# A change to a kernel

A Trainium2 kernel in raw Bass. Each change is traced through the code before it is run; then its result is given, and at the end why.

## The inputs

From the reference program:

~~~python
D_MODEL = 1024
BATCH = 1
SEQ = 1024
DEPTH = 1
DEC_BATCH = 1
DEC_SEQ = 256
PAST_LEN = 128
D_MIX = D_MODEL
HY_WIDTH = D_MIX // 2
HY_STREAMS = 3
SHORT_CONV = 3
FILT_BANDS = 16
FILT_EMB = 1 + 2 * FILT_BANDS
FILT_HIDDEN = 64
DECAY_TARGET = 1e-2
FAST_DECAY_PCT = 0.3
SLOW_DECAY_PCT = 1.5
N_HEADS = 8
QK_NOPE = 64
QK_ROPE = 32
QK_DIM = QK_NOPE + QK_ROPE
V_DIM = 64
MLA_WIDTH = N_HEADS * V_DIM
Q_LORA = 256
KV_LORA = 128
ROPE_THETA = 10000.0
Q_BLOCK = 128
D_FF = 4 * D_MODEL
PLE_DIM = 256
EPS = 1e-6
IN_COLS = HY_STREAMS * HY_WIDTH + Q_LORA + KV_LORA + QK_ROPE
kernel_name = "hymba_hyena_mla_encoder"
F32 = jnp.float32
~~~

The reference program's inputs, by name, type and shape:

~~~text
x_prompt: float32 [1, 1024, 1024]
x_sample: float32 [1, 256, 1024]
p_prompt: float32 [1, 1, 1024, 256]
p_sample: float32 [1, 1, 256, 256]
attn_norm_w: float32 [1, 1024]
w_in: float32 [1, 1024, 1952]
conv_w: float32 [1, 3, 1536]
conv_b: float32 [1, 1536]
filt_w1: float32 [1, 33, 64]
filt_b1: float32 [1, 64]
filt_freq: float32 [1, 64]
filt_w2: float32 [1, 64, 64]
filt_b2: float32 [1, 64]
filt_w3: float32 [1, 64, 1024]
filt_bias: float32 [1, 512]
q_a_norm_w: float32 [1, 256]
w_q_b: float32 [1, 256, 768]
kv_a_norm_w: float32 [1, 128]
w_kv_b: float32 [1, 128, 1024]
q_norm_w: float32 [1, 96]
k_norm_w: float32 [1, 96]
hy_out_norm_w: float32 [1, 512]
mla_out_norm_w: float32 [1, 512]
w_out: float32 [1, 1024, 1024]
mlp_norm_w: float32 [1, 1024]
w_mlp1: float32 [1, 1024, 4096]
w_mlp2: float32 [1, 4096, 1024]
w_ple_gate: float32 [1, 1024, 1024]
w_ple_proj: float32 [1, 256, 1024]
ple_norm_w: float32 [1, 1024]
~~~

## The kernel

This version passes the check below. Parts that the changes do not touch are left out, as marked.

~~~python
import math
from contextlib import ExitStack
import numpy as np
import concourse.bass as bass
from concourse import mybir
F32 = mybir.dt.float32
F32R = mybir.dt.float32r
ALU = mybir.AluOpType
ACT = mybir.ActivationFunctionType
AX = mybir.AxisListType
P = 128
D = 1024
LP, LS = 1024, 256
T = LP + LS
KD = D // P
# ... lines 16 to 19 left out
BANK = 512
# ... lines 21 to 31 left out
B_IN = 0
B_ATT = B_IN + 16
# ... lines 34 to 39 stand in the diff
J_IN = 0
J_ATT = J_IN + 16
J_HY = J_ATT
J_MLA = J_HY + 8
J_MLP = J_MLA + 8
J_PLE = J_MLP + NPROD
J_GATE = J_PLE + 8
# ... lines 47 to 54 stand in the diff
          ("kr_norm", 1), ("filt_b1", 1), ("filt_freq", 1), ("filt_b2", 1), ("eps", 1)]
PCOL, _n = {}, 0
# ... lines 57 to 76 left out
        self.before, self.per = self.start + self.count, per
# ... lines 78 to 81 left out
def build(nc, A, OUT):
    with ExitStack() as ctx:
# ... lines 84 to 91 left out
        TB, GB = 4 * T, 4 * BANK
# ... lines 93 to 104 left out
        root = at("root", 20, R4 + 8 * TB)
        rinv = at("rinv", 20, R4 + 8 * TB + 96)
        gmax = at("gmax", 4, R4 + 8 * TB + 192)
        ones, ident = con[:, 0:P], con[:, P:2 * P]
# ... lines 109 to 111 left out
        def tok(t, k):
            return t[:, k * T:(k + 1) * T]
        def par(name, k=0):
            return prm[:, PCOL[name] + k:PCOL[name] + k + 1]
        SMALL = R4 + 8 * TB
# ... lines 117 to 121 left out
        kvrow = at("kvrow", P, SMALL + 832, parts=10)
# ... lines 123 to 196 left out
        dsq, dss, drc, dt = [at(n, T, R3 + k * TB) for k, n in enumerate(["dsq", "dss", "drc", "dt"])]
        X = at("X", KD * T, R4)
# ... lines 199 to 201 left out
        tiles = {}
# ... lines 203 to 206 left out
        HALF = T // 2
        def raw(name, h=None):
            t = tiles[name][0]
            return t[:, :] if h is None else t[:, h * HALF:(h + 1) * HALF]
        def hi_of(name):
            return tiles[name][1][:, 0:HALF]
        def lo_of(name):
            return tiles[name][1][:, HALF:T]
# ... lines 215 to 221 stand in the diff
        parts = [("H4", "H5"), ("H6", "H7")]
        wraw = [wst[1], wst[0], at("wraw2", 1024, R3)]
        s3_, s2_ = raw("X6")[:, 0:BANK], raw("X6")[:, BANK:2 * BANK]
        s1_, s4_ = raw("X7")[:, 0:BANK], raw("X7")[:, BANK:2 * BANK]
# ... lines 226 to 230 left out
        w2tmp = [raw("H6")[:, 0:BANK], raw("H6")[:, BANK:2 * BANK]]
        w2a = [wst[1], wraw[2], wst[0], tiles["H7"][0]]
        w2b = [at(f"w2b{p}", 1024, R3 + 4096 * (p + 1)) for p in range(4)]
        HH = [tok(XH, 4 + k) for k in range(4)]
        HL = [tok(XL, 4 + k) for k in range(4)]
# ... lines 236 to 241 stand in the diff
            return ps[:, s:s + T]
        def bank(k, n=BANK):
            return ps[:, k * BANK:k * BANK + n]
# ... lines 245 to 254 left out
        mm_done, acc_free = sem("mm_done"), sem("acc_free")
# ... lines 256 to 263 left out
        x_in = [sem(f"x_in{k}") for k in range(KD)]
# ... lines 265 to 271 left out
        kv_sq, kv_var, kvf_ready, rows_out, kvb_in = [
            sem(n) for n in ("kv_sq", "kv_var", "kvf_ready", "rows_out", "kvb_in")]
        lat_n, lat_hi, lat_lo, lat_out, latr_out, lq_out = [
            sem(n) for n in ("lat_n", "lat_hi", "lat_lo", "lat_out", "latr_out", "lq_out")]
        lq_sq, lq_ev, epsq_ready, ys_out, y_in, gated = [
            sem(n) for n in ("lq_sq", "lq_ev", "epsq_ready", "ys_out", "y_in", "gated")]
# ... lines 278 to 282 left out
        kp_mm, kp_ev, kss_mm, kss_ev, kinvt_ready, turned, rows_ready = [
            sem(n) for n in ("kp_mm", "kp_ev", "kss_mm", "kss_ev", "kinvt_ready", "turned", "rows_ready")]
# ... lines 285 to 291 left out
        diag_ready, mix_add = sem("diag_ready"), sem("mix_add")
        side_mm, side_free, res_ready = sem("side_mm"), sem("side_free"), sem("res_ready")
# ... lines 294 to 298 left out
        x_scaled = sem("x_scaled")
        n_sq, n_sum, n_rt, n_hi, n_lo = [sem(n) for n in ("n_sq", "n_sum", "n_rt", "n_hi", "n_lo")]
        h_v, h_hi, h_lo = sem("h_v"), sem("h_hi"), sem("h_lo")
        pp_sq, sig_used, y_done, y_out = sem("pp_sq"), sem("sig_used"), sem("y_done"), sem("y_out")
        p1_read, P1_READ = spec_ev, GROUPS
# ... lines 304 to 309 stand in the diff
        block = ctx.enter_context(nc.Block())
        def first_source(kk, c):
            tile, h = {B11: (T1, 0), B21: (B22, 0), T3: (T1, 1), T2: (T4, 0), T4: (T4, 1), T1: (T1, 1), B22: (B22, 1)}[c]
            return raw(combo[tile][kk], h)
# ... lines 314 to 377 left out
        def _(sp):
# ... lines 379 to 540 left out
            for k in range(3):
                sp.wait_ge(n_sq, k + 1)
                sp.wait_ge(n_lo, k + 1)
                sp.dma_start(tok(X, k), tok(A["xT"], k)).then_inc(x_in[k], 16)
            sp.wait_ge(rows_ready, 3)
            sp.dma_start(A["hyd"].rearrange("a (t p) -> (a t) p", p=P), hyf[:, :]).then_inc(rows_out, 16)
            sp.wait_ge(rows_out, 48)
            sp.wait_ge(c_f, 48)
            sp.dma_start(rhy[:, :], A["hyd"].broadcast_to([P, T])).then_inc(kscale_in[2], 16)
            sp.wait_ge(n_lo, CT)
            sp.wait_ge(n_sq, CT)
            sp.dma_start(tok(X, 3), tok(A["xT"], 3)).then_inc(x_in[3], 16)
# ... lines 553 to 555 left out
            for k in range(CT, KD):
                sp.dma_start(tok(X, k), tok(A["xT"], k)).then_inc(x_in[k], 16)
            sp.wait_ge(rows_ready, 4)
            sp.dma_start(A["kid"].rearrange("h (t p) -> (h t) p", p=P), fact[:, :]).then_inc(rows_out, 16)
            sp.wait_ge(rows_out, 64)
# ... lines 561 to 566 left out
            def store_x(j):
                sp.wait_ge(acc_free, J_MLA + j + 1)
                m = MORD[j]
                sp.dma_start(A["xd"][m], tok(X, m)).then_inc(x_in[m], 16)
            def load_w1(b):
                n = (b - 3) // 2
                if b >= 3:
                    sp.wait_ge(s_add, S_ADD + 4 * n + (3 if b % 2 == 0 else 4))
                    sp.wait_ge(w_lo, weight_lo(7 * n + (4 if b % 2 == 0 else 2)))
                sp.dma_start(wraw[b % 3][:, :], A["wm"][b]).then_inc(mw_in[b % 3], 16)
            def store_hidden(n, at_, tile, h, f):
                sp.wait_ge(h_hi, 4 * n + at_)
                sp.dma_start(A["hd"][f][:, h * HALF:(h + 1) * HALF], raw(*tile)).then_inc(h_out[n % 2], 16)
# ... lines 580 to 582 left out
            load_w1(0)
            for j in range(2, 4):
                store_x(j)
            sp.wait_ge(w_lo, B_OUT + 8)
# ... lines 587 to 594 stand in the diff
                                 A["hd"][8 * c + 2 * k + kind // 2][:, kind % 2 * HALF:(kind % 2 + 1) * HALF]
# ... lines 596 to 599 left out
            def load_sum(g):
                for p in range(4):
                    m, h = (p, g) if g < 2 else (4 + p, 3 - g)
                    sp.dma_start(tok(X, m)[:, h * HALF:(h + 1) * HALF], A["xd"][m][:, h * HALF:(h + 1) * HALF]
# ... lines 604 to 610 stand in the diff
                    sp.wait_ge(h_out[1], H_OUT + 64 * 7)
# ... lines 612 to 621 left out
                    load_hidden(0, 3)
# ... lines 623 to 629 stand in the diff
                    for p in (2, 3):
# ... lines 631 to 635 left out
            for k in range(KD):
                sp.wait_ge(x_in[k], 48)
# ... lines 638 to 655 left out
            for k in range(2):
                sp.dma_start(pst[k][:, :], tok(A["pT"], k)).then_inc(pst_in, 16)
# ... lines 658 to 661 left out
            with sp.Fori(0, 7) as m:
                sp.wait_ge(y_done, m + 1)
                sp.dma_start(OUT[:, bass.ds(m * T, T)], X[:, bass.ds(m * T, T)]).then_inc(y_out, 16)
            for c, (o, n) in enumerate(TOKENS):
                sp.wait_ge(y_done, 8 + c)
                sp.dma_start(OUT[:, 7 * T + o:7 * T + o + n], X[:, 7 * T + o:7 * T + o + n]).then_inc(y_out, 16)
            sp.wait_ge(y_out, 16 * 10)
        @block.scalar
        def _(act):
            fn = nc.scalar.activation
            def split(b, free=None):
# ... lines 673 to 675 left out
                fn(wh[b % 2][:, :], wst[b % 2][:, :], ACT.Copy).then_inc(w_hi, 1)
            def split_att(b, free=None):
# ... lines 678 to 680 left out
                fn(wh[b % 2][:, 0:BANK], wst[b % 2][:, 0:BANK], ACT.Copy).then_inc(w_hi, 1)
            def x_hi_part(k):
                act.wait_ge(x_in[k], 16)
                fn(tok(XH, k), tok(xraw, k), ACT.Identity, scale=par("attn_norm", k)).then_inc(x_hi, 1)
            def token_sums(t):
                act.wait_ge(xt_in[t % 5], 16 * (t // 5 + 1))
                fn(xt[t % 5][:, :], xt[t % 5][:, :], ACT.Square, accum_out=xsum[:, t:t + 1]).then_inc(x_sum, 1)
# ... lines 688 to 911 left out
            def output_square(k):
# ... lines 913 to 918 left out
                ins.then_inc(n_sq, 1)
# ... lines 920 to 933 left out
            for n in range(TURNS * NH):
# ... lines 935 to 958 left out
                if n == 71:
                    act.wait_ge(turned, 3)
                    fn(hyf[:, :], bank(7, P)[0:10, :], ACT.Copy).then_inc(rows_ready, 1)
# ... lines 962 to 970 left out
            def mixer_hi(k):
                act.wait_ge(om_scaled, k + 1)
                for c, o, n in SEG:
                    q = k * TZ + c
# ... lines 975 to 981 stand in the diff
            fn(fact[:, :], bank(7, P)[0:80, :], ACT.Copy).then_inc(rows_ready, 1)
# ... lines 983 to 987 left out
            def x_part(k):
                fn(xh[k], tok(X, k), ACT.Copy).then_inc(n_hi, 1)
            def scale_x(j):
                m, kk = MORD[j], j // 2
                act.wait_ge(acc_free, J_MLA + j + 1)
# ... lines 993 to 1006 stand in the diff
                    act.wait_ge(n_lo, KD + COUNT[kk, {T4: T2, T1: B11, B22: B21}[c]])
                elif kk == 3:
                    act.wait_ge(mm_done, J_MLA + KD)
                fn(hi_of(combo[c][kk]), first_source(kk, c), ACT.Copy).then_inc(n_hi, 1)
            def weight_hi(i):
                if i < 2:
                    act.wait_ge(mm_done, J_MLA + 6)
                elif i < 4:
                    act.wait_ge(mm_done, J_MLA + 8)
                else:
                    act.wait_ge(mm_done, product_done(i - 4))
                if i < 112:
                    n, q = i // 7, i % 7
                    if q in (0, 2):
                        act.wait_ge(*w1_loaded(2 * n))
                    elif q == 4:
                        act.wait_ge(*w1_loaded(2 * n + 1))
                    else:
                        act.wait_ge(s_add, S_ADD + 4 * n + {3: 1, 1: 2, 5: 3, 6: 4}[q])
                    f1, f2 = wraw[2 * n % 3], wraw[(2 * n + 1) % 3]
                    src = [f1[:, 0:BANK], s2_, f1[:, BANK:1024], s3_, f2[:, BANK:1024], s1_, s4_][q]
                else:
                    c, q, p = (i - 112) // 28, (i - 112) % 28 // 4, i % 4
                    if q < 2:
                        act.wait_ge(*w2_loaded(c, p, False))
                    elif q == 4:
                        act.wait_ge(*w2_loaded(c, p, True))
                    else:
                        act.wait_ge(s_add, second_sum(c, {2: 4 + 2 * p, 3: p, 5: 12 + p, 6: 5 + 2 * p}[q]))
                    f1, f2 = w2a[p], w2b[p]
                    src = [f1[:, 0:BANK], f1[:, BANK:1024], w2tmp[p % 2], f1[:, 0:BANK], f2[:, BANK:1024],
                           f2[:, 0:BANK], f1[:, BANK:1024]][q]
                fn(ring[i % 4][0][:, :], src, ACT.Copy).then_inc(w_hi, 1)
            def first_product_out(n):
# ... lines 1041 to 1046 stand in the diff
                fn(raw(*tile), raw(*tile), ACT.Square).then_inc(h_hi, 1)
            def second_hi(j, kk):
# ... lines 1049 to 1057 left out
                else:
                    act.wait_ge(t_add, second_added(c, {3: 0, 2: 1, 4: 2, 5: 3}[q], kk))
# ... lines 1060 to 1104 stand in the diff
                        second_hi(0, 2 * (i - 109) + kk)
            for i in range(112):
                if i == 0:
                    hidden_square(15, 4, (parts[1][0], 1))
                if i + 3 < 112:
                    weight_hi(112 + i + 3)
# ... lines 1111 to 1118 left out
                if i == 106:
# ... lines 1120 to 1122 left out
                    for k in range(2):
                        fn(xh[6 + k], pst[k][:, :], ACT.Copy).then_inc(h_hi, 1)
            split(B_PLE, (mm_done, product_done(222)))
            split(B_PLE + 1, (mm_done, product_done(223)))
            for m in range(KD):
                act.wait_ge(mm_done, J_PLE + m + 1)
# ... lines 1129 to 1136 stand in the diff
                    split(B_GATE + m // 4, (mm_done, J_PLE + m + 1))
                if m < 6:
# ... lines 1139 to 1141 left out
            for m in range(KD):
                j = J_GATE + m
                if m == 0:
                    side_root(1, D)
                act.wait_ge(mm_done, j + 1)
                act.wait_ge(acc_free, j - NPROD)
# ... lines 1148 to 1154 stand in the diff
                    for c, (o, n) in enumerate(TOKENS):
                        act.wait_ge(mm_done, j + 1 + c)
                        fn(dsq[:, o:o + n], acc(j + 1)[:, o:o + n], ACT.Sigmoid).then_inc(acc_free, 1)
# ... lines 1158 to 1160 left out
        def _(pool):
# ... lines 1162 to 1198 left out
            def first_weights(n, late):
                f1, f2 = wraw[2 * n % 3], wraw[(2 * n + 1) % 3]
                a11, a12, a21, a22 = f1[:, 0:BANK], f1[:, BANK:1024], f2[:, 0:BANK], f2[:, BANK:1024]
                if not late:
                    pool.wait_ge(*w1_loaded(2 * n))
                    pool.wait_ge(*w1_loaded(2 * n + 1))
                    if n:
                        pool.wait_ge(w_lo, weight_lo(7 * n - 7 + 3))
# ... lines 1207 to 1213 stand in the diff
                else:
                    if n:
# ... lines 1216 to 1222 stand in the diff
            first_weights(0, False)
# ... lines 1224 to 1227 left out
            def second_add(c, kind, kk):
                a, b = hid[kk]
                if kind == 0:
                    pool.wait_ge(h_in[1], H_IN + 64 * (c + 1))
                    pool.wait_ge(h_in[3], H_IN + 64 * (c + 1))
                    G.tensor_tensor(raw(a, 1), raw(b, 1), raw(a, 1), ALU.subtract).then_inc(t_add, 1)
                elif kind == 1:
                    pool.wait_ge(n_lo, operand_lo_done(28 * c + kk))
                    pool.wait_ge(t_add, second_added(c, 0, kk))
                    G.tensor_tensor(raw(a, 0), raw(a, 1), raw(a, 0), ALU.add).then_inc(t_add, 1)
                elif kind == 2:
                    pool.wait_ge(n_lo, operand_lo_done(28 * c + 4 + kk))
                    pool.wait_ge(t_add, second_added(c, 1, kk))
                    G.tensor_tensor(raw(b, 0), raw(b, 0), raw(a, 0), ALU.subtract).then_inc(t_add, 1)
                else:
                    pool.wait_ge(n_lo, operand_lo_done(28 * c + 8 + kk))
                    G.tensor_tensor(raw(a, 0), raw(b, 1), raw(a, 0), ALU.subtract).then_inc(t_add, 1)
            def second_weights(c, kind, p):
                f1, f2 = w2a[p], w2b[p]
                a11, a12, a21, a22 = f1[:, 0:BANK], f1[:, BANK:1024], f2[:, 0:BANK], f2[:, BANK:1024]
                at_ = 112 + 28 * c
                if kind == 3:
                    pool.wait_ge(*w2_loaded(c, p, True))
                    pool.wait_ge(w_lo, weight_lo(at_ + p))
                    G.tensor_tensor(a11, a11, a21, ALU.subtract).then_inc(s_add, 1)
                elif kind == 2:
                    if p >= 2:
                        pool.wait_ge(w_lo, weight_lo(at_ + 8 + p - 2))
                    elif c:
                        pool.wait_ge(w_lo, weight_lo(at_ - 28 + 8 + p + 2))
# ... lines 1258 to 1261 left out
                elif kind == 4:
                    pool.wait_ge(w_lo, weight_lo(at_ + 4 + p))
# ... lines 1264 to 1288 left out
        def _(dve):
# ... lines 1290 to 1299 left out
            def diagonal(d, col=0):
                st.settle()
                st.link(V.reciprocal(rinv[:, col:col + 10], root[:, col:col + 10]))
                for t in range(10):
                    scale(sub(d, t), ident, rinv[:, col + t:col + t + 1])
                tell(diag_ready)
# ... lines 1306 to 1312 left out
            def scale(o, a, c):
                st.did(V.tensor_scalar(o, a, c, None, ALU.mult))
            def tiles(t, k):
# ... lines 1316 to 1901 left out
            def output_scale(k):
                dve.wait_ge(hz_in[k], 48)
                for c, o, n in SEG:
                    q = slice(k * TZ + c, k * TZ + c + n)
# ... lines 1906 to 1915 stand in the diff
                j = J_HY + m
# ... lines 1917 to 1919 left out
                V.tensor_tensor(prod[m % 2][:, :], acc(j), rhy[:, :], ALU.mult).then_inc(acc_free, 1)
                dve.wait_ge(acc_free, j + 1)
                dve.wait_ge(x_in[m], 32)
                V.tensor_tensor(tok(X, m), tok(X, m), prod[m % 2][:, :], ALU.add).then_inc(res_ready, 1)
            def mla_residual(q):
# ... lines 1925 to 1927 left out
                V.tensor_tensor(tok(X, m), tok(X, m), acc(j), ALU.add).then_inc(acc_free, 1)
# ... lines 1929 to 1958 left out
            split(B_OUT + 5, (B_OUT + 1) % 2)
# ... lines 1960 to 1972 stand in the diff
                V.tensor_tensor(lo_of(name), first_source(kk, c), hi_of(name).bitcast(F32), ALU.subtract).then_inc(n_lo, 1)
            def first_add(kk, c):
                b11, b12 = raw(combo[T1][kk], 0), raw(combo[T1][kk], 1)
                b21, b22 = raw(combo[B22][kk], 0), raw(combo[B22][kk], 1)
# ... lines 1977 to 1982 stand in the diff
                    if name[0] == "X":
                        dve.wait_ge(x_in[int(name[1])], 48)
                    dve.wait_ge(t_add, added(kk, 0))
                    V.tensor_tensor(t2, b12, b11, ALU.add).then_inc(t_add, 1)
                elif c == T4:
                    dve.wait_ge(t_add, added(kk, 1))
                    V.tensor_tensor(t4, b21, t2, ALU.subtract).then_inc(t_add, 1)
                else:
                    dve.wait_ge(n_lo, KD + COUNT[kk, T3])
                    V.tensor_tensor(b12, b22, t2, ALU.subtract).then_inc(t_add, 1)
            def weight_low(i):
                if i < 112:
                    n, q = i // 7, i % 7
                    f1, f2 = wraw[2 * n % 3], wraw[(2 * n + 1) % 3]
                    src = [f1[:, 0:BANK], s2_, f1[:, BANK:1024], s3_, f2[:, BANK:1024], s1_, s4_][q]
                else:
                    q, p = (i - 112) % 28 // 4, i % 4
                    f1, f2 = w2a[p], w2b[p]
                    src = [f1[:, 0:BANK], f1[:, BANK:1024], w2tmp[p % 2], f1[:, 0:BANK], f2[:, BANK:1024],
                           f2[:, 0:BANK], f1[:, BANK:1024]][q]
                h, l = ring[i % 4]
                dve.wait_ge(w_hi, weight_lo(i))
                V.tensor_tensor(l[:, :], src, h[:, :].bitcast(F32), ALU.subtract).then_inc(w_lo, 1)
            def hidden_part(tile, h):
                V.scalar_tensor_tensor(raw(*tile), raw(*tile), 0.0, dss[:, h * HALF:(h + 1) * HALF], ALU.max, ALU.mult
                                       ).then_inc(h_v, 1)
            def product_out(i):
                n, q = i // 7, i % 7
                a, b = parts[n % 2]
                p1, u2, u3, c11 = raw(a, 0), raw(a, 1), raw(b, 0), raw(b, 1)
                done = PS_READ + 7 * n
                dve.wait_ge(mm_done, product_done(i))
                def add(to, term):
                    V.tensor_tensor(two(to), slot(i), two(term), ALU.add).then_inc(ps_read, 1)
                if q == 1:
# ... lines 2018 to 2026 stand in the diff
                    add(u3, u2)
                elif q == 4:
# ... lines 2029 to 2045 stand in the diff
                dve.wait_ge(n_hi, operand_lo_done(4 * j + kk))
                src = [raw(a, 0), raw(b, 0), raw(a, 0), raw(a, 1), raw(b, 0), raw(a, 0), raw(b, 1)][q]
                name = buf[j % 3][kk]
                V.tensor_tensor(lo_of(name), src, hi_of(name).bitcast(F32), ALU.subtract).then_inc(n_lo, 1)
            def output_sum(i):
# ... lines 2051 to 2053 left out
                x11, x12 = tok(X, p)[:, 0:HALF], tok(X, p)[:, HALF:T]
                x21, x22 = tok(X, 4 + p)[:, 0:HALF], tok(X, 4 + p)[:, HALF:T]
                s16 = raw(*first_sum[p])
                if i >= 4:
                    dve.wait_ge(ps_read, base + i - 3)
                if c == 0 and i == 0:
                    dve.wait_ge(n_lo, operand_lo_done(0))
                if c == 0 and q in (1, 3, 5):
                    for g in {1: (0,), 3: (2, 3), 5: (1,)}[q]:
                        dve.wait_ge(x_in[g], 48 + 64)
                def add(x):
                    return V.tensor_tensor(two(x), two(x), slot(112 + i), ALU.add)
                if q == 0:
                    if c:
                        add(s16)
# ... lines 2069 to 2075 left out
                elif q == 5:
# ... lines 2077 to 2080 left out
                if c == 3 and q in (2, 4, 5) or c == 0 and q == 1:
# ... lines 2082 to 2137 stand in the diff
            product_out(111)
            for i in range(112):
                if i:
                    output_sum(i - 1)
                if i + 3 < 112:
                    weight_low(112 + i + 3)
# ... lines 2144 to 2158 left out
            split(B_PLE, B_PLE % 2)
            dve.wait_ge(mm_done, product_done(223))
# ... lines 2161 to 2167 stand in the diff
                    x_part(m)
            for k in range(6, 8):
                x_part(k)
            dve.wait_ge(n_rt, 2)
            diagonal(drc)
            side_take(1, dss)
            for m in range(KD):
# ... lines 2175 to 2178 left out
                for c, (o, n) in enumerate(TOKENS if m == 7 else [(0, T)]):
                    dve.wait_ge(acc_free, J_GATE - NPROD + m + 1 + c)
                    V.tensor_tensor(dt[:, o:o + n], dt[:, o:o + n], dsq[:, o:o + n], ALU.mult).then_inc(sig_used, 1)
                    dve.wait_ge(sig_used, m + 1 + c)
                    V.tensor_tensor(tok(X, m)[:, o:o + n], tok(X, m)[:, o:o + n], dt[:, o:o + n], ALU.add).then_inc(y_done, 1)
# ... lines 2184 to 2186 left out
        def _(pe):
            mm = nc.tensor.matmul
# ... lines 2189 to 2197 left out
            def slot_ready(j):
                if j >= 2:
                    pe.wait_ge(acc_free, (j if j < J_PLE else j - NPROD) - 1)
# ... lines 2201 to 2555 left out
            def hyena_factor_turn():
                pe.wait_ge(norm_pow, 1)
                nc.tensor.transpose(bank(7, P)[0:10, :], hpow[:, :], ident).then_inc(turned, 1)
            def output_sums(k, half):
                pe.wait_ge(n_sq, CT + [1, 2, 4, 3][k])
                if k == 0 and half == 0:
                    pe.wait_ge(rows_ready, 3)
# ... lines 2563 to 2567 left out
            def output_factor_turn():
                pe.wait_ge(o_fac, 1)
                nc.tensor.transpose(bank(7, P)[0:80, :], fac[:, :], ident).then_inc(turned, 1)
            scores(0)
            scores(1)
            for n in range(TURNS * NH):
# ... lines 2574 to 2581 left out
                if n in (66, 67):
# ... lines 2583 to 2604 stand in the diff
                return {k: [f] for k, f in zip(at, steps) if k is not None}
# ... lines 2606 to 2621 left out
            def product(i, xs, waits=()):
# ... lines 2623 to 2625 left out
                for kk in range(4):
# ... lines 2627 to 2629 left out
                    for a, b in ((h, hi_of), (h, lo_of), (l, hi_of)):
                        for c in range(2):
                            ins = mm(out[:, c, :], a[:, w], two(b(xs[kk]))[:, c, :],
                                     start=kk == 0 and a is h and b is hi_of, stop=kk == 3 and a is l)
# ... lines 2634 to 2642 stand in the diff
                    pe.wait_ge(ps_read, PS_READ + u // 7 * 7 + (0, 1, 2, 3, 4, 6, 7)[u % 7])
# ... lines 2644 to 2653 stand in the diff
                    pe.wait_ge(ps_read, PS_READ + 105 + (3, 4, 6, 7)[i])
# ... lines 2655 to 2801 left out
def kernel(**inputs):
# ... lines 2803 to 2824 left out
    aps = {k: nc.dram_tensor(k, v.shape, F32, kind="ExternalInput").ap()
           for k, v in arrays.items()}
    for name in ("hz", "ys"):
        aps[name] = nc.dram_tensor(name, (CT, P, T), F32, kind="Internal").ap()
    aps["lat"] = nc.dram_tensor("lat", (3, P, T), F32, kind="Internal").ap()
    aps["lk"] = nc.dram_tensor("lk", (2, P, T), F32, kind="Internal").ap()
    aps["kvd"] = nc.dram_tensor("kvd", (1, T), F32, kind="Internal").ap()
    aps["kid"] = nc.dram_tensor("kid", (NH, T), F32, kind="Internal").ap()
    aps["xd"] = nc.dram_tensor("xd", (KD, P, T), F32, kind="Internal").ap()
    aps["hd"] = nc.dram_tensor("hd", (32, P, T), F32, kind="Internal").ap()
    aps["hyd"] = nc.dram_tensor("hyd", (1, T), F32, kind="Internal").ap()
    aps["kf"] = nc.dram_tensor("kf", (GROUPS, P, 1024), F32, kind="Internal").ap()
# ... lines 2837 to 2841 left out
~~~

## The check

Each version is built for the chip and then run in the instruction-level simulator with its race detector on. The run must end, and the outputs must be finite and agree with the reference within bounds. A version can fail by a data race, a semaphore race, a deadlock, NaN or inf, wrong values, a read of memory that it has not written, or a refusal by the build. The simulator fills memory that was never written with NaN and refuses most reads of bytes that still belong to an earlier tile.

## Change 1, to the kernel above

~~~diff
--- before.py
+++ after.py
@@ -34,6 +34,7 @@
 B_OUT = B_ATT + 7
 B_MLP = B_OUT + 8
 NPROD = 16 * 7 + 4 * 28
+THREE = 12
 B_PLE = B_MLP + NPROD
 B_GATE = B_PLE + 2
 B_END = B_GATE + 8
@@ -47,8 +48,8 @@
 MORD = [0, 4, 1, 5, 2, 6, 3, 7]
 B11, T2, B21, T3, T4, T1, B22 = range(7)
 LOWS = [(), [(0, B11), (0, B21)], [(0, T3), (0, T2)], [(1, B11), (1, B21), (0, T4)], [(1, T3), (1, T2), (0, T1)],
-        [(2, B11), (2, B21), (1, T4)], [(2, T3), (2, T2), (0, B22)],
-        [(3, B11), (3, T2), (3, B21), (2, T4), (3, T3), (1, T1), (2, T1), (3, T4), (3, T1), (1, B22), (2, B22), (3, B22)]]
+        [(2, B11), (2, B21), (1, T4)], [(2, T3), (2, T2), (3, B11)],
+        [(0, B22), (3, T2), (3, B21), (2, T4), (3, T3), (3, T4), (1, T1), (2, T1), (3, T1), (1, B22), (2, B22), (3, B22)]]
 COUNT = {kc: n + 1 for n, kc in enumerate(sum((list(t) for t in LOWS), []))}
 PARAMS = [("attn_norm", 8), ("mlp_norm", 8), ("ple_norm", 8), ("hy_norm", 4), ("mla_norm", 4),
           ("q_a", 2), ("kv_a", 1), ("conv", 48), ("filt_bias", 4), ("q_norm", 1), ("k_norm", 1),
@@ -215,7 +216,7 @@
         def two(x):
             return x.rearrange("p (b c) -> p b c", b=2)
         def slot(i):
-            n = i % 3 if i < 6 else (i - 3) % 4
+            n = i % 3 if i < THREE else (i - THREE + 3) % 4
             return ps[:, n * 1024:n * 1024 + 1024].rearrange("p (b c) -> p b c", b=2)[:, :, 0:HALF // 2]
         combo = [["U0", "U4", "V6", "H0"], ["U1", "U5", "V7", "H1"], ["U2", "U6", "W2", "H2"], ["U3", "U7", "W3", "H3"],
                  ["V2", "V5", "X1", "X3"], ["V0", "V3", "X0", "X5"], ["V1", "V4", "X4", "X2"]]
@@ -236,6 +237,8 @@
         rest = at("rest", 16 * T, R1)
         pp = [tok(rest, 4 + k) for k in range(4)] + [tok(rest, 12 + k) for k in range(4)]
         pst = [drc, dss]
+        late_x = [("H5", 5), ("H6", 6), ("H7", 7)]
+        rrow = kvrow
         ps = ctx.enter_context(nc.psum_tensor("ps", [P, 8 * BANK], F32))
         def acc(j):
             s = j % 2 * 3 * BANK
@@ -304,6 +307,7 @@
         ps_read, PS_READ = zt_ev, 10
         t_add, T_ADD = zt_mm, 10
         s_add, S_ADD = spec_mm, GROUPS
+        r_in, R_IN = y_in, 16
         h_out, H_OUT = tab_in, 80
         h_in, H_IN = hz_in, 48
         mw_in, MW_IN = xt_in + kscale_in, [32] * 5 + [16, 64, 64]
@@ -587,8 +591,21 @@
             load_w1(1)
             for j in range(4, 8):
                 store_x(j)
-            sp.wait_ge(side_mm, 3)
+            sp.wait_ge(mm_done, J_MLA + KD)
+            for name, j in late_x:
+                m = MORD[j]
+                sp.wait_ge(x_in[m], 48)
+                sp.dma_start(raw(name), A["xd"][m]).then_inc(x_in[m], 16)
+            sp.wait_ge(n_sum, 4)
             load_w1(2)
+            load_w1(3)
+            load_w1(4)
+            load_w1(5)
+            sp.wait_ge(rows_ready, 5)
+            sp.dma_start(A["kvd"].rearrange("a (t p) -> (a t) p", p=P), rrow[:, :]).then_inc(rows_out, 16)
+            sp.wait_ge(rows_out, 80)
+            sp.wait_ge(side_mm, 1)
+            sp.dma_start(dss[:, :], A["kvd"].broadcast_to([P, T])).then_inc(r_in, 16)
             def load_hidden(c, kind):
                 for k in range(4):
                     sp.dma_start(raw(hid[k][kind // 2], kind % 2),
@@ -604,7 +621,7 @@
                                  ).then_inc(x_in[g], 16)
             for n in range(16):
                 a, b = parts[n % 2]
-                if 2 * n + 3 < 32:
+                if 1 < n and 2 * n + 3 < 32:
                     load_w1(2 * n + 3)
                 if n == 15:
                     sp.wait_ge(mm_done, product_done(105))
@@ -623,7 +640,7 @@
                     sp.wait_ge(w_lo, weight_lo(7 * 15 + 4))
                     load_w2(0, 2, False)
                 store_hidden(n, 1, (b, 1), 0, 2 * n)
-                if 2 * n + 4 < 32:
+                if 0 < n and 2 * n + 4 < 32:
                     load_w1(2 * n + 4)
                 if n == 15:
                     sp.wait_ge(mm_done, product_done(105 + 3))
@@ -975,7 +992,7 @@
                     ins = fn(HH[k][:, o:o + n], om[:, q:q + n], ACT.Identity, scale=par("mla_norm", k))
                 ins.then_inc(n_hi, 1)
             def side_root(q, n):
-                act.wait_ge(side_mm, 3 * q + 1)
+                act.wait_ge(side_mm, q + 1)
                 fn(root[:, 0:10], bank(6)[:, 0:10], ACT.Sqrt, bias=par("eps"), scale=1.0 / n).then_inc(n_rt, 1)
             split(B_OUT + 2, (mm_done, J_HY + 2))
             act.wait_ge(turned, 4)
@@ -993,14 +1010,22 @@
                 name = combo[B22 if j % 2 else T1][kk]
                 if name[0] == "X":
                     act.wait_ge(x_in[int(name[1])], 48)
-                fn(raw(name), tok(X, m), ACT.Identity, scale=par("mlp_norm", m)).then_inc(x_scaled, 1)
+                for h in (1, 0) if j == 7 else ():
+                    ins = fn(raw(name, h), tok(X, m)[:, h * HALF:(h + 1) * HALF], ACT.Identity, scale=par("mlp_norm", m))
+                    ins.then_inc(x_scaled, 1)
+                if j < 7:
+                    fn(raw(name), tok(X, m), ACT.Identity, scale=par("mlp_norm", m)).then_inc(x_scaled, 1)
             def square_x(j):
-                if j:
-                    act.wait_ge(n_sum, j)
-                fn(dsq[:, :], tok(X, MORD[j]), ACT.Square).then_inc(n_sq, 1)
+                if j > 1:
+                    act.wait_ge(n_sum, j - 1)
+                fn((dsq if j else dss)[:, :], tok(X, MORD[j]), ACT.Square).then_inc(n_sq, 1)
+            def square_late(j):
+                name = late_x[j - 5][0]
+                act.wait_ge(x_in[MORD[j]], 64)
+                fn(raw(name), raw(name), ACT.Square).then_inc(n_sq, 1)
             def first_hi(kk, c):
                 if c in (B11, B21):
-                    act.wait_ge(x_scaled, 2 * kk + (1 if c == B11 else 2))
+                    act.wait_ge(x_scaled, 2 * kk + (1 if c == B11 else 3 if kk == 3 else 2))
                 else:
                     act.wait_ge(t_add, added(kk, {T3: 0, T2: 1, T4: 3, T1: 3, B22: 3}[c]))
                 if c in (T4, T1, B22):
@@ -1041,6 +1066,8 @@
                 act.wait_ge(mm_done, product_done(7 * n))
                 if n >= 2:
                     act.wait_ge(h_out[n % 2], H_OUT + 64 * (n // 2))
+                elif n:
+                    act.wait_ge(n_sum, 6)
                 fn(two(raw(parts[n % 2][0], 0)), slot(7 * n), ACT.Copy).then_inc(p1_read, 1)
             def hidden_square(n, at_, tile):
                 act.wait_ge(h_v, 4 * n + at_)
@@ -1060,45 +1087,66 @@
                 src = [raw(a, 0), raw(b, 0), raw(a, 0), raw(a, 1), raw(b, 0), raw(a, 0), raw(b, 1)][q]
                 fn(hi_of(buf[j % 3][kk]), src, ACT.Copy).then_inc(n_hi, 1)
             for j in range(KD):
+                if j == 7:
+                    weight_hi(1)
+                    weight_hi(2)
                 scale_x(j)
-                square_x(j)
+                if j == 6:
+                    weight_hi(0)
+                if j < 7:
+                    for kk, c in LOWS[j]:
+                        if kk < 3:
+                            first_hi(kk, c)
+                if j < 3:
+                    square_x(j)
+                elif 4 <= j < 6:
+                    square_x(j - 1)
                 if j in (1, 3):
                     split(B_OUT + 6 + j // 2, (mm_done, J_MLA + j + 1))
-                if j < 7:
-                    for kk, c in LOWS[j]:
-                        first_hi(kk, c)
                 if j == 6:
-                    weight_hi(0)
-                    act.wait_ge(mm_done, J_MLA + KD)
                     first_hi(3, B11)
+                    first_hi(0, B22)
+            weight_hi(3)
             first_hi(3, T2)
-            weight_hi(1)
             first_hi(3, B21)
+            first_product_out(0)
             first_hi(2, T4)
-            first_product_out(0)
-            weight_hi(2)
             first_hi(3, T3)
+            weight_hi(4)
+            square_late(5)
+            first_hi(3, T4)
             first_hi(1, T1)
             first_hi(2, T1)
-            weight_hi(3)
-            first_hi(3, T4)
-            side_root(0, D)
             first_hi(3, T1)
+            weight_hi(5)
+            square_late(6)
             for kk in range(1, 4):
                 first_hi(kk, B22)
+            weight_hi(6)
+            square_late(7)
             for i in range(1, 112):
                 n, q = i // 7, i % 7
                 a, b = parts[n % 2]
                 if q == 1 and n:
                     first_product_out(n)
-                weight_hi(i + 3)
-                if q == 3:
+                if i > 3:
+                    weight_hi(i + 3)
+                if i == 9:
+                    side_root(0, D)
+                if i == 10:
+                    act.wait_ge(turned, 5)
+                    fn(rrow[:, :], bank(6, P)[0:10, :], ACT.Copy).then_inc(rows_ready, 1)
+                if i in (13, 14):
+                    for at_, tile in enumerate(((parts[i - 13][1], 1), (parts[i - 13][0], 0), (parts[i - 13][1], 0),
+                                                (parts[i - 13][0], 1))):
+                        hidden_square(i - 13, at_ + 1, tile)
+                if n > 1 and q == 3:
                     hidden_square(n, 1, (b, 1))
-                if q == 5:
+                if n > 1 and q == 5:
                     hidden_square(n, 2, (a, 0))
-                if q == 6:
+                if n > 1 and q == 6:
                     hidden_square(n, 3, (b, 0))
-                if q == 0:
+                if n > 2 and q == 0:
                     hidden_square(n - 1, 4, (parts[(n - 1) % 2][0], 1))
                 if i in (109, 110):
                     for kk in range(2):
@@ -1129,8 +1177,9 @@
                 if m == 0:
                     act.wait_ge(w_lo, B_PLE)
                     act.wait_ge(ps_read, PS_READ + 112 + 112)
-                act.wait_ge(n_sum, KD + m)
-                fn(dsq[:, :], acc(J_PLE + m + 1), ACT.Square).then_inc(pp_sq, 1)
+                if m > 1:
+                    act.wait_ge(n_sum, KD - 1 + m - 1)
+                fn((dsq if m else dss)[:, :], acc(J_PLE + m + 1), ACT.Square).then_inc(pp_sq, 1)
                 act.wait_ge(acc_free, J_PLE - NPROD + m)
                 fn(pp[m], acc(J_PLE + m + 1), ACT.Copy).then_inc(acc_free, 1)
                 if m in (3, 7):
@@ -1148,7 +1197,7 @@
                 if m:
                     act.wait_ge(sig_used, m)
                 else:
-                    act.wait_ge(n_sum, 2 * KD)
+                    act.wait_ge(n_sum, 2 * (KD - 1))
                 if m < 7:
                     fn(dsq[:, :], acc(j + 1), ACT.Sigmoid).then_inc(acc_free, 1)
                 else:
@@ -1207,7 +1256,7 @@
                         pool.wait_ge(s_add, S_ADD + 4 * n)
                     else:
                         pool.wait_ge(x_in[6], 48)
-                        pool.wait_ge(n_sq, 8 + 6)
+                        pool.wait_ge(x_scaled, 6)
                     G.tensor_tensor(s3_, a11, a21, ALU.subtract).then_inc(s_add, 1)
                     pool.wait_ge(s_add, S_ADD + 4 * n + 1)
                     G.tensor_tensor(s2_, a22, s3_, ALU.subtract).then_inc(s_add, 1)
@@ -1216,7 +1265,7 @@
                         pool.wait_ge(w_lo, weight_lo(7 * n - 7 + 6))
                     else:
                         pool.wait_ge(x_in[7], 48)
-                        pool.wait_ge(n_sq, 8 + 8)
+                        pool.wait_ge(x_scaled, 9)
                     G.tensor_tensor(s1_, a21, a22, ALU.add).then_inc(s_add, 1)
                     pool.wait_ge(s_add, S_ADD + 4 * n + 2)
                     G.tensor_tensor(s4_, a12, s2_, ALU.subtract).then_inc(s_add, 1)
@@ -1906,10 +1955,10 @@
                     tt(om[:, q], om[:, q], fx[k][:, o:o + n], ALU.mult)
                 tell(om_scaled)
             def side_take(q, dst):
-                dve.wait_ge(side_mm, 3 * q + 2)
+                dve.wait_ge(side_mm, 3)
                 st.link(V.tensor_copy(dst[:, 0:2 * BANK], ps[:, 6 * BANK:8 * BANK]))
                 tell(side_free)
-                dve.wait_ge(side_mm, 3 * q + 3)
+                dve.wait_ge(side_mm, 4)
                 st.link(V.tensor_copy(dst[:, 2 * BANK:T], bank(6, LS)))
                 tell(side_free)
             def hyena_residual(m):
@@ -1960,13 +2009,10 @@
             def x_part(k):
                 dve.wait_ge(n_hi, KD + 28 + 112 + k + 1)
                 V.tensor_tensor(xl[k], tok(X, k), xh[k].bitcast(F32), ALU.subtract).then_inc(n_lo, 1)
-            def add_square(m, ready):
+            def add_square(m, ready, square=None):
                 dve.wait_ge(*ready)
-                if m % KD == 0:
-                    V.tensor_copy(dss[:, :], dsq[:, :]).then_inc(n_sum, 1)
-                else:
-                    dve.wait_ge(n_sum, m)
-                    V.tensor_tensor(dss[:, :], dss[:, :], dsq[:, :], ALU.add).then_inc(n_sum, 1)
+                dve.wait_ge(n_sum, m - 1)
+                V.tensor_tensor(dss[:, :], dss[:, :], dsq[:, :] if square is None else square, ALU.add).then_inc(n_sum, 1)
             def first_lo(kk, c):
                 name = combo[c][kk]
                 dve.wait_ge(n_hi, KD + COUNT[kk, c])
@@ -1977,6 +2023,8 @@
                 t2, t4 = raw(combo[T4][kk], 0), raw(combo[T4][kk], 1)
                 if c == T3:
                     dve.wait_ge(x_scaled, 2 * kk + 2)
+                    if kk >= 2:
+                        dve.wait_ge(n_sq, 8 + 5 if kk == 3 else 8 + 3)
                     V.tensor_tensor(b12, b22, b12, ALU.subtract).then_inc(t_add, 1)
                 elif c == T2:
                     name = combo[T4][kk]
@@ -2018,9 +2066,11 @@
                     dve.wait_ge(p1_read, P1_READ + n + 1)
                     add(u2, p1)
                 elif q == 2:
+                    if n < 2:
+                        dve.wait_ge(n_sum, 5 + 2 * n)
                     add(c11, p1)
                     dve.wait_ge(ps_read, done + 2)
-                    if n:
+                    if n > 1:
                         hidden_part((b, 1), 0)
                 elif q == 3:
                     dve.wait_ge(ps_read, done + 1)
@@ -2029,17 +2079,20 @@
                     dve.wait_ge(ps_read, done + 3)
                     add(p1, u3)
                     dve.wait_ge(ps_read, done + 4)
-                    hidden_part((a, 0), 0)
+                    if n > 1:
+                        hidden_part((a, 0), 0)
                 elif q == 5:
                     add(u2, u2)
                     add(u3, u3)
                     dve.wait_ge(ps_read, done + 6)
-                    hidden_part((b, 0), 1)
+                    if n > 1:
+                        hidden_part((b, 0), 1)
                 elif q == 6:
                     dve.wait_ge(ps_read, done + 5)
                     add(u2, u2)
                     dve.wait_ge(ps_read, done + 7)
-                    hidden_part((a, 1), 1)
+                    if n > 1:
+                        hidden_part((a, 1), 1)
             def second_lo(j, kk):
                 q = j % 7
                 a, b = hid[kk]
@@ -2082,56 +2135,76 @@
                     dve.wait_ge(ps_read, base + i + 1)
                     x = {1: x11, 2: x12, 4: x21, 5: x22}[q]
                     st.link(V.tensor_tensor(x, x, s16, ALU.add))
+            def held_hidden(n):
+                a, b = parts[n]
+                dve.wait_ge(r_in, R_IN + 16)
+                for tile, h in (((b, 1), 0), ((a, 0), 0), ((b, 0), 1), ((a, 1), 1)):
+                    hidden_part(tile, h)
+            def late_square(j):
+                add_square(j, (n_sq, 8 + j + 1), raw(late_x[j - 5][0]))
             for j in range(KD):
                 mla_residual(j)
-                if j:
-                    add_square(j - 1, (n_sq, 8 + j))
+                if j == 2:
+                    add_square(1, (n_sq, 8 + 2))
+                if j in (4, 5):
+                    add_square(j - 2, (n_sq, 8 + j - 1))
                 if j in (1, 3):
                     split(B_OUT + 6 + j // 2, (B_OUT + j // 2) % 2)
+                if j == 6:
+                    weight_low(0)
                 if j == 7:
-                    first_lo(3, B11)
+                    weight_low(1)
                 if j % 2:
                     first_add(j // 2, T3)
                     first_add(j // 2, T2)
                 if j < 7:
                     for kk, c in LOWS[j]:
-                        first_lo(kk, c)
+                        if kk < 3:
+                            first_lo(kk, c)
                 if j and j % 2 == 0:
                     first_add(j // 2 - 1, T4)
                     first_add(j // 2 - 1, T1)
                 if j == 6:
-                    weight_low(0)
+                    first_lo(3, B11)
+                    first_lo(0, B22)
             first_lo(3, T2)
-            weight_low(1)
-            add_square(7, (n_sq, 8 + 8))
             first_lo(3, B21)
+            weight_low(2)
             first_lo(2, T4)
-            weight_low(2)
             first_lo(3, T3)
+            weight_low(3)
+            product_out(1)
             first_add(3, T4)
             first_add(3, T1)
+            weight_low(4)
+            add_square(4, (n_sq, 8 + 5))
+            late_square(5)
+            first_lo(3, T4)
+            product_out(2)
+            weight_low(5)
             first_lo(1, T1)
             first_lo(2, T1)
-            weight_low(3)
-            product_out(1)
-            first_lo(3, T4)
-            product_out(2)
-            weight_low(4)
-            dve.wait_ge(n_rt, 1)
-            diagonal(dsq)
             first_lo(3, T1)
+            product_out(3)
+            weight_low(6)
             for kk in range(1, 4):
                 first_lo(kk, B22)
-            product_out(3)
-            weight_low(5)
-            side_take(0, dss)
-            hidden_part((parts[0][1], 1), 0)
             product_out(4)
-            weight_low(6)
-            for i in range(4, 112):
+            weight_low(7)
+            late_square(6)
+            for i in range(5, 112):
                 if i > 5:
                     product_out(i - 1)
                 weight_low(i + 3)
+                if i == 6:
+                    late_square(7)
+                if i == 10:
+                    dve.wait_ge(n_rt, 1)
+                    V.reciprocal(rinv[:, 0:10], root[:, 0:10]).then_inc(diag_ready, 1)
+                if i == 13:
+                    held_hidden(0)
+                if i == 14:
+                    held_hidden(1)
                 if i in (109, 110):
                     for kk in range(2):
                         second_lo(0, 2 * (i - 109) + kk)
@@ -2161,7 +2234,8 @@
             split(B_PLE + 1, (B_PLE + 1) % 2)
             dve.wait_ge(h_lo, 2)
             for m in range(KD):
-                add_square(KD + m, (pp_sq, m + 1))
+                if m:
+                    add_square(KD - 1 + m, (pp_sq, m + 1))
                 if m in (3, 7):
                     split(B_GATE + m // 4, (B_GATE + m // 4) % 2)
                 if m < 6:
@@ -2583,22 +2657,23 @@
                     hyena_sums(range(5 * (n - 66), 5 * (n - 66) + 5))
                 if n == 70:
                     hyena_factor_turn()
-            def side_sums(q):
-                if q:
-                    pe.wait_ge(side_free, 2 * q)
-                pe.wait_ge(n_sum, (q + 1) * KD)
-                for t in range(10):
+            def side_sums(q, tiles=range(10)):
+                pe.wait_ge(n_sum, (q + 1) * (KD - 1))
+                for t in tiles:
                     ins = mm(bank(6)[:, t:t + 1], sub(dss, t), ones[:, 0:1], start=True, stop=True)
-                ins.then_inc(side_mm, 1)
+                if 9 in tiles:
+                    ins.then_inc(side_mm, 1)
+            def r_turn():
+                pe.wait_ge(diag_ready, 2)
+                nc.tensor.transpose(bank(6, P)[0:10, :], rinv[:, 0:10], ident).then_inc(turned, 1)
             def side_spread(q, part):
                 pe.wait_ge(diag_ready, 2 + q)
-                d = drc if q else dsq
                 if part:
-                    pe.wait_ge(side_free, 2 * q + 1)
-                    ins = mm(bank(6, LS), ones, d[:, 2 * BANK:T], start=True, stop=True)
+                    pe.wait_ge(side_free, 1)
+                    ins = mm(bank(6, LS), ones, drc[:, 2 * BANK:T], start=True, stop=True)
                 else:
                     for n in range(2):
-                        ins = mm(bank(6 + n), ones, d[:, n * BANK:(n + 1) * BANK], start=True, stop=True)
+                        ins = mm(bank(6 + n), ones, drc[:, n * BANK:(n + 1) * BANK], start=True, stop=True)
                 ins.then_inc(side_mm, 1)
             def asides(q, *at):
                 steps = [lambda: side_sums(q), lambda: side_spread(q, 0), lambda: side_spread(q, 1)]
@@ -2634,9 +2709,9 @@
                 ins.then_inc(mm_done, 1)
             for i in range(112):
                 n, q = i // 7, i % 7
-                u = i - 3 if i < 6 else i - 4
-                if i == 6:
-                    pe.wait_ge(side_free, 2)
+                u = i - 3 if i < THREE else i - 4
+                if i == THREE:
+                    pe.wait_ge(rows_ready, 5)
                 elif u >= 0 and u % 7 == 0:
                     pe.wait_ge(p1_read, P1_READ + u // 7 + 1)
                 elif u >= 0:
@@ -2644,10 +2719,10 @@
                 product(i, combo[q], [(n_lo, KD + COUNT[kk, q]) for kk in range(4)] if n == 0 else ())
                 if i == 0:
                     pe.wait_ge(acc_free, J_MLP)
-                if i == 1:
-                    side_sums(0)
-                if i in (2, 3):
-                    side_spread(0, i - 2)
+                if i in (8, 9):
+                    side_sums(0, range(5 * (i - 8), 5 * (i - 8) + 5))
+                if i == 10:
+                    r_turn()
             for i in range(112):
                 j = i // 4
                 if i < 4:
~~~

### Trace

1. Hunks in order.
- `THREE = 12`; `LOWS` reorders (3,B11), (0,B22) and (3,T4).
- `slot(i)` rotates three PSUM slots until i = 12.
- New `late_x` (H5, H6, H7 for j = 5, 6, 7), `rrow = kvrow`, and `r_in = y_in` with base 16.
- SP reloads three xd tiles into H tiles on `x_in[m]`, hoists `load_w1(3..5)`, writes kvd and broadcasts it into dss. The `load_w1` guards in its loop change.
- `side_root` and `side_take` take new `side_mm` counts.
- ACT: `scale_x` is halved for j = 7, squares move, `n_sum`/`n_sq` counts shift, and `hidden_square` for n = 0, 1 moves to i = 13, 14.
- Pool waits on `x_scaled` instead of `n_sq`.
- DVE: `add_square` loses its copy; `held_hidden`, `late_square` and a bare reciprocal are added.
- PE: `side_sums` is split, `r_turn` is new, and i = 12 waits on `rows_ready`.

2. Do the PSUM slots stay apart? Products 0..11 take slots 0,1,2 cyclically. Product 11 has u = 8, and both are slot 2. Product 12 takes (12-12+3)%4 = 3, banks 6 and 7. Product 13 takes slot 0, and u = 9 was slot 0. Product 111 takes 102%4 = 2 and product 112 takes slot 3, as 108 did, so `PS_READ + 105 + 3` still names the right reader. Bank 6 is used by `side_sums`, then by `r_turn` into `bank(6, P)[0:10, :]`. ACT copies it with `rows_ready`, and `pe.wait_ge(rows_ready, 5)` before product 12 closes the bank.

3. The phase also moves at the end. Product 223 was in slot 0 and is now in slot 2 (214%4), banks 4 and 5; product 222 is in slot 1, banks 2 and 3. The first PLE result goes to `acc(257)`, banks 3 to 5. Could PE overwrite an unread product? The PE wait is left out. The printed DVE order puts `split(B_PLE, ...)` near the end, and the place of the last `output_sum` is left out. No finding rests here.

4. The r row chain. `side_sums` needs `n_sum` 7. `add_square(1)` makes 1, j = 2, 3, 4 make 2, 3, 4, and the late ones make 5, 6, 7. PE issues `side_sums` at i = 8, 9 (`side_mm` 1). ACT takes the root at i = 9, DVE the reciprocal at i = 10 (`diag_ready` 2), PE turns it (`turned` 5), ACT copies it (`rows_ready` 5), and SP stores and broadcasts (`rows_out` 80). DVE waits `r_in` 32 at i = 13.
   Is there a cycle? SP reaches `rows_ready` 5 after `load_w1(5)`, which needs `s_add` +8 and the low of weight 9. DVE gives that at i = 6, ACT gives its high at i = 6 after product 5, and Pool's second group needs only loads 2 and 3. No cycle. ACT at i = 11 needs load 4, already issued. Load 6 follows `store_hidden(1, 1, ...)`, which ACT feeds at i = 14, while weight 21 is asked for at i = 18. That holds.

5. Is dss overwritten early? The broadcast waits `side_mm` 1, after all ten column sums have read it. The transpose's output is 10 partitions by 128 columns in fp32, legal for PSUM, and `rrow` has 10 partitions. Whether y_in really stands at 16 is left out.

6. `side_mm` for q = 1: `side_sums(0)` gives 1, `side_sums(1)` 2, the spreads 3 and 4. `side_root(1)` waits 2 and `side_take` waits 3 and 4. `side_free` is 1 after the first take and `side_spread` part 1 waits 1. `diag_ready` goes to 3, and 2+q = 3. These agree.

7. Tile reuse in H5..H7. `product_out(2)` waits `n_sum` 5 before writing H5's second half, DVE's `late_square(5)` being the reader. For n = 1, `first_product_out` waits `n_sum` 6 before H6, and `product_out(9)` waits 7 before H7. `late_square(7)` is issued at DVE i = 6, ahead of it. Ordered.

8. `x_scaled`: j = 0..6 give 7, and j = 7 gives 8 (half 1) and 9 (half 0). `first_hi(3, B21)` waits 2*3+3 = 9. T3 waits 8 and reads the second halves, the half written first. Pool waits 6 for X6 (j = 5 was the sixth) and 9 for X7 (j = 7 complete). With `n_sq` gone from these waits, does a square still read X6 or X7? The late squares read the H copies, so the source read is SP's DMA of xd. No DMA reads X there after `x_in` 48.
   `first_add` T3 waits `n_sq` 13 for kk = 3 and 11 for kk = 2, covering squares of tiles whose X slots are reused.

9. Now the count on `x_in`. Each `x_in[m]` gains 16 at the first load, 16 at the load into X (the residual waits 32) and 16 at `store_x`: 48. The change adds `sp.dma_start(raw(name), A["xd"][m]).then_inc(x_in[m], 16)` for j = 5, 6, 7. With `MORD = [0, 4, 1, 5, 2, 6, 3, 7]` those are m = 6, 3 and 7, which now stand at 64. Does anybody use x_in[3] later with base 48? `load_sum(g)` issues four DMAs, p = 0..3, each with `.then_inc(x_in[g], 16)`. The reader in `output_sum` is unchanged: `for g in {1: (0,), 3: (2, 3), 5: (1,)}[q]: dve.wait_ge(x_in[g], 48 + 64)`.

10. For g = 0, 1, 2 the total is 48+64 = 112 and the wait needs all four loads. For g = 3 it is 64+64 = 128, yet the wait asks 112. Any three of the four loads of group 3 can meet it, or partial counts of all four. Those loads write `tok(X, 4 + p)[:, 0:HALF]` (h = 3-3 = 0), and at q = 3 the DVE reads and writes X parts for each p. The Trainium skill's DMA page says that completion is not FIFO per issuing engine and that DMAs sharing a semaphore can fill each other's count. So nothing orders the fourth load with the DVE add.

11. Could another printed wait cover it? The other `x_in` waits ask 48, and `act.wait_ge(x_in[MORD[j]], 64)` is earlier. No printed line waits for x_in[3] at 128. x_in[6] and x_in[7] have no `load_sum` user, since g is 0..3, so their extra 16 is harmless.

12. Weighing: the slot rotation and the tile reuse close on printed lines, and the r row (the base of `y_in`) and the PLE entry stay partly unseen. The x_in[3] count is off by 16 on every schedule. The wait of 112 can be met by differing subsets of four unordered DMA increments, and this is met at `output_sum` q = 3, c = 0, p = 0, before the adds on X4..X7 that would be the matching data race. The forecast is a semaphore race on `x_in[3]`, with a data race on these tiles as the neighbouring reading.

Verdict before the run: it fails with a semaphore race (chance of passing: 8 in 100).

### Result

The version failed with a semaphore race.

~~~text
SemaphoreRace: DVE (I-7093) waits for semaphore $130 x_in3 >= 112, which can be met by SP (I-850) (incremented it to 80), SP (I-851) (incremented it to 96), SP (I-852) (incremented it to 112) and also by SP (I-851) (incremented it to 96), SP (I-852) (incremented it to 112), SP (I-853) (incremented it to 128): on hardware the wait may pass after either.
~~~

## Trying a fix

Steps 9 and 10 found it: SP I-850 to I-853 are the four `load_sum(3)` increments, from 64 to 128, and DVE I-7093 still waits for 112. The wait must include the late reload's 16, for `x_in[3]` only.

~~~diff
--- before.py
+++ after.py
@@ -2114,5 +2114,5 @@
                 if c == 0 and q in (1, 3, 5):
                     for g in {1: (0,), 3: (2, 3), 5: (1,)}[q]:
-                        dve.wait_ge(x_in[g], 48 + 64)
+                        dve.wait_ge(x_in[g], (64 if g == 3 else 48) + 64)
                 def add(x):
                     return V.tensor_tensor(two(x), two(x), slot(112 + i), ALU.add)
~~~

At 128 all four group 3 loads must have landed; groups 0, 1 and 2 gained nothing and keep 112. By steps 9 and 10 the increments of `x_in[3]` add up to 128, so the wait is reachable. The other `x_in` waits, of 48 and 64, precede later increments in order. The remaining risk lies after this point: the last products now sit in other PSUM slots, and the wait before the first PLE result is left out. A pass is the likelier outcome. Chance of passing: 82 in 100.

The patched version passed the check.

The pass confirms that raising the wait to 128 for group 3 cures the fault; it was not run on a chip. The patched wait asks for the same four loads of the group as the wait did before the change, and the patch undoes no part of the change. The forecast's "The other `x_in` waits, of 48 and 64" is false: `x_hi_part` waits for 16 and the residual for `dve.wait_ge(x_in[m], 32)`. Nor do all of them precede the later increments: the last `sp.wait_ge(x_in[k], 48)` comes after the late reload, and that reload may come before the DVE's wait of 48 for X3 in `first_add`. On `x_in[3]` these waits of 48 are still safe, because SP itself waits for 48 before it issues the late reload, so every later increment is ordered after the ones they count.

## Why change 1 failed

The message shows the rule: an increment that a wait does not count, but that can stand in for one that it counts, must be ordered after the wait or after the increments that it counts. The four loads of the group are ordered in neither way. Before the change `48 + 64` was the full total for every group, so only all four loads met it.

A chip would be harmed. The Trainium skill's DMA page says that DMAs are not completed in issue order and that increments of DMAs in flight can fill each other's count. The DVE could then add to the first half of an X4..X7 tile whose load has not landed, or the load could overwrite the sum.

The trace in hindsight. The forecast before the first run was right: a semaphore race on `x_in[3]`. Steps 9 and 10 decided it.

Step 4, "Pool's second group needs only loads 2 and 3", is false: `first_weights` with n = 1 also waits on `w_lo` for weight_lo(3) and weight_lo(6). Step 11, "The other `x_in` waits ask 48", is false: the code also prints waits for 16 and 32.

The base of `y_in` in step 5 and the PLE entry in step 3 rested on left-out lines. The failure does not settle the PLE entry; the patched version's pass settles both, for the simulator only. Step 12's data race was not reported; it follows from the same short wait, and the patched version lacks it.

To carry over. When a change adds an increment to a reused semaphore, recount the absolute waits on it for each index, passing index tables such as `MORD` through by hand, since only some indices may shift.
